# A change to a kernel

A Trainium2 kernel in raw Bass. Each change is traced through the code before it is run; then its result is given, and at the end why.

## The inputs

From the reference program:

~~~python
D_MODEL = 1024
BATCH = 1
SEQ = 512
DEPTH = 2
EXPAND = 2
D_INNER = EXPAND * D_MODEL
N_MEM = 256
EPS = 1e-6
NEG = -1e30
BIG = 1e30
POOL_WINDOWS = (2, 4, 8, 16)
POOL_WIDTH = 3 * D_INNER // 8
POOL_GROUP = POOL_WIDTH // len(POOL_WINDOWS)
RET_HEADS = 4
RET_DK = 128
RET_DV = 192
RET_CHUNK = 128
ROPE_BASE = 10000.0
MEM_HEADS = 4
MEM_DH = 128
MEM_WIDTH = MEM_HEADS * MEM_DH
NSA_HEADS = 12
NSA_KV = 2
NSA_HPG = NSA_HEADS // NSA_KV
NSA_DH = 128
CMP_BLOCK = 32
CMP_STRIDE = 16
CMP_HIDDEN = 256
SLC_BLOCK = 64
SLC_TOPK = 8
WINDOW = 512
NSA_QBLOCK = 32
REL_BUCKETS = 32
REL_MAX_DIST = 128
EVEN_SPLITS = (POOL_WIDTH, RET_HEADS * RET_DK, RET_HEADS * RET_DK, RET_HEADS * RET_DV, MEM_WIDTH, D_INNER)
ODD_SPLITS = (NSA_HEADS * NSA_DH,) + (NSA_KV * NSA_DH,) * 6 + (3 * NSA_HEADS, MEM_WIDTH, D_INNER)
EVEN_COLS = sum(EVEN_SPLITS)
ODD_COLS = sum(ODD_SPLITS)
DEPTH_2 = 1
FOURIER_WIDTH = D_MODEL // 2
FOURIER_GROUPS = 4
SSM_WIDTH = D_MODEL // 2
SSM_GROUP_CH = 16
def setup_inputs(seed=0):
    out = dict(first_inputs(seed))
    for name, value in second_inputs(seed + 1).items():
        if name != "x":
            out[name + "_2"] = value
    return out
def setup_inputs(seed=0):
    import zlib
    import numpy as np
    out = dict(_drawn_inputs(seed))
    spreads = {}
    factors = {'mem_norm_g': 5.456,
     'od_cmp_pe': 2.803,
     'od_cmp_b1': 46.024,
     'mix_norm_g_2': 2.912,
     'ssm_A_re_2': 64.0,
     'router_group_b_2': 15.666,
     'router_expert_b_2': 20.141,
     'final_norm_g_2': 8.107,
     'ssm_B_re_2': 2.764,
     'ssm_B_im_2': 2.688,
     'ssm_C_re_2': 2.878,
     'ssm_C_im_2': 2.97,
     'ffn_norm_g_2': 4.013}
    for name, (base, spread) in spreads.items():
        noise = np.random.default_rng([zlib.crc32(name.encode()), seed]).standard_normal(out[name].shape)
        drawn = base * np.exp(spread * noise) if base else spread * noise
        out[name] = __import__('jax').numpy.asarray(drawn.astype(out[name].dtype))
    for name, factor in factors.items():
        out[name] = (out[name] * factor).astype(out[name].dtype)
    return out
~~~

## The kernel

This version passes the check below. Parts that the changes do not touch are left out, as marked.

~~~python
from contextlib import ExitStack, contextmanager
import numpy as np
import concourse.bass as bass
from concourse import mybir
ALU = mybir.AluOpType
ACT = mybir.ActivationFunctionType
AX_X = mybir.AxisListType.X
F32 = mybir.dt.float32
F32R = mybir.dt.float32r
I32 = mybir.dt.int32
U32 = mybir.dt.uint32
P = 128
S = 512
NT = S // P
D = 1024
KD = D // P
EPS = 1e-6
BIG = 1e30
POOL_W, N_WIN = 768, 4
WINDOWS = (2, 4, 8, 16)
PG = POOL_W // N_WIN
PH = PG // 2
RH, RDK, RDV = 4, 128, 192
MH, MDH, N_MEM = 4, 128, 256
# ... lines 25 to 27 left out
NH, NKV, DH = 12, 2, 128
# ... lines 29 to 34 left out
GP = SG // 2
# ... lines 36 to 38 left out
DE = 512
KE = DE // P
SLOTS = 64
# ... lines 42 to 44 left out
SLOT = 4096
RING, NRING = 0, 3
# ... lines 47 to 49 left out
U0 = Y0 + 8192
Z0 = U0 + 8192
# ... lines 52 to 55 left out
def shape_constants():
# ... lines 57 to 70 left out
    band = []
# ... lines 72 to 102 left out
def view(k, off, *shape):
    n = int(np.prod(shape))
    ap = [t[:, off - lo:off - lo + n] for lo, hi, t in k.mem if lo <= off and off + n <= hi][0]
    if len(shape) == 2:
        return ap.rearrange("p (a b) -> p a b", a=shape[0])
    if len(shape) == 3:
        return ap.rearrange("p (a b c) -> p a b c", a=shape[0], b=shape[1])
    if len(shape) == 4:
        return ap.rearrange("p (a b c d) -> p a b c d", a=shape[0], b=shape[1], c=shape[2])
    return ap
def rounded(k, name, off, a, b):
    home = k.nc.alloc_sbuf_tensor_at(name, [P, a * b], F32R, offset=k.base + 4 * off).ap()
# ... lines 115 to 126 left out
        self.sem, self.n = sem, 0
    def inc(self, ins, by=1):
# ... lines 129 to 156 left out
        self.ps = ctx.enter_context(nc.psum_tensor("ps", [P, 8, 512], F32))
# ... lines 158 to 167 left out
        self.misc = C0 + 256
    def lasting_sem(self, name):
        return self.ctx.enter_context(self.nc.semaphore(name))
    def sem(self, name):
        s = self.nc.alloc_semaphore(name)
        self.phase_sems.append(s)
        return s
# ... lines 175 to 190 left out
    def link(self, eng, ins, which=None):
        c = which or self.dve_step
        c.inc(ins)
        eng.wait_ge(c.sem, c.n)
    def slot(self, n):
        return RING + ((n + (n >= 4)) % NRING) * SLOT
def weight_chunks(k):
    d = k.d
    w = []
    def cols(phase, src, lo, n):
# ... lines 201 to 227 left out
        use = PHASES.index(k.chunks[n][0])
# ... lines 229 to 243 left out
        self.i, self.n, self.what, self.col, self.width, self.turned, self.t = i, n, what, col, width, turned, t
        self.last, self.done, self.evac, self.place = last, done, evac, place
        self.bank = i % 8
# ... lines 247 to 249 left out
    for c, (what, lo, n, turned) in enumerate(table):
# ... lines 251 to 293 left out
        self.what, self.col, self.width, self.turned, self.t = what, col, width, turned, t
        self.evac, self.place, self.bank = evac, place, 4 * (block % 2) + t
class SplitProjection:
    def __init__(self, k, name, table, src, on_act=(), after=None):
        self.k, self.after = k, after
# ... lines 299 to 303 left out
        for n, (what, lo, w, turned) in enumerate(self.table):
# ... lines 305 to 312 left out
        self.loaded = [k.sem(f"{name}_piece_loaded{i}") for i in range(2)]
# ... lines 314 to 325 left out
    def sync(self, sp, begun=0):
# ... lines 327 to 332 left out
    def scalar_split(self, act, n):
        if n < len(self.table):
            act.wait_ge(self.loaded[n % 2], 16 * (n // 2 + 1))
            if n >= 2:
                act.wait_ge(self.group_done, self.upto[n - 2])
            elif self.after:
                act.wait_ge(self.after.group_done, self.after.upto[n - 2])
            act.copy(self.part(n, 0), self.raw(n)).then_inc(self.high, 1)
    def vector_split(self, dve, n):
        if n < len(self.table):
            dve.wait_ge(self.high, n + 1)
            dve.tensor_tensor(self.part(n, 1), self.raw(n), self.part(n, 0).bitcast(F32),
                              ALU.subtract).then_inc(self.low, 1)
# ... lines 346 to 378 left out
class Norm:
# ... lines 380 to 384 left out
        self.sd = k.stat[:, stat + 2 * T:stat + 3 * T]
        self.rs = k.stat[:, stat + 3 * T:stat + 4 * T]
        self.squared, self.mean, self.root = k.sem(name + "_squared"), k.sem(name + "_mean"), k.sem(name + "_root")
        self.normed, self.turned, self.ready = k.sem(name + "_normed"), k.sem(name + "_turned"), k.sem(name + "_uT")
        self.low = k.sem(name + "_low_ready")
        self.prior = prior
    def scalar_sums(self, act, loaded=None):
        for m in range(self.T):
# ... lines 393 to 396 left out
            ins = act.activation(self.scratch, self.src[:, m, :], ACT.Square, accum_out=self.ss[:, m:m + 1])
# ... lines 398 to 410 left out
    def tensor_turn(self, pe, normed=None):
        if normed is None:
            pe.wait_ge(self.normed, self.T)
        for kk in range(KD):
# ... lines 415 to 424 left out
    def scalar_high(self, act):
        for kk in range(KD):
            act.wait_ge(self.turned, kk + 1)
            act.activation(self.k.u_parts[:, 0, kk, :], self.k.ps[:, kk, :], ACT.Copy,
                           scale=self.gT[:, kk:kk + 1]).then_inc(self.ready, 1)
    def vector_low(self, dve):
        for kk in range(KD):
# ... lines 432 to 435 left out
    def scalar_out(self, act):
        for kk in range(KD):
            act.wait_ge(self.turned, (kk | 1) + 1)
            act.activation(self.uT[:, kk, :], self.turned_to(kk), ACT.Copy,
                           scale=self.gT[:, kk:kk + 1]).then_inc(self.ready, 1)
# ... lines 441 to 445 left out
        self.normed = [view(k, Y0 + 2048 * i + 1024, D) for i in range(2)]
        self.gains = [view(k, Y0 + 2048 * (2 + i) + 1024, D) for i in range(len(gains))]
        self.ss, self.sd, self.rs = ([k.stat[:, 12 * i + 4 * j:12 * i + 4 * j + 4] for i in range(2)] for j in range(3))
# ... lines 449 to 600 left out
def mem_in(k):
# ... lines 602 to 607 left out
    k.mv = [view(k, Z0 + 10240, MT, 512), view(k, Z0 + 12288, MT, 512)]
    const_loaded, ident_loaded, gain_loaded = (k.sem(n) for n in ("const_loaded", "ident_loaded", "gain_loaded"))
    pp = Prep(k)
    table, hot, tab = view(k, Y0 + 2048, NH), view(k, Y0 + 2064, 2048), view(k, Y0 + 4112, 2048)
# ... lines 612 to 618 left out
    with k.block() as block:
# ... lines 620 to 715 left out
        def _(dve):
# ... lines 717 to 725 left out
            def take_read_out():
                for i in range(4):
                    dve.wait_ge(pp.c_T, i + 1)
                    by_half = k.ps[:, (7, 0, 1, 2)[i], :].rearrange("p (q a c) -> p q a c", a=2, c=SC)
                    for a in range(2):
                        half = slice(SN * a, SN * (a + 1))
                        ins = dve.tensor_scalar(pp.CT[half, i // 2, GP * (i % 2):GP * (i % 2 + 1), :], by_half[half, :, a, :],
# ... lines 733 to 812 left out
def even_in(k):
    nc, d = k.nc, k.d
    x_nat = view(k, H0, NT, D)
    za = view(k, H0, NT, POOL_W)
    rq, rk = view(k, Z0, NT, 512), view(k, Z0 + 2048, NT, 512)
    rv = view(k, Z0 + 4096, NT, RH * RDV)
# ... lines 819 to 832 left out
    with k.block() as block:
# ... lines 834 to 868 left out
        def _(act):
            turn.scalar_high(act)
            pr.scalar_split(act, 0)
            for g in pr.groups:
                if g.t == 0:
                    pr.scalar_split(act, g.n + 1)
                if g.t == 0 and g.part and 1 <= g.block <= 4:
                    s, bank = g.block - 1, 4 * ((g.block + 1) % 2)
                    for i in range(4):
# ... lines 878 to 880 left out
                        act.copy(W1[i // 2][:, i % 2, :], k.ps[:, bank + i, :]).then_inc(w_out, 1)
# ... lines 882 to 891 left out
        def _(dve):
# ... lines 893 to 895 left out
            for g in pr.groups:
# ... lines 897 to 902 left out
                if g.what in ("rq", "rk"):
                    dve.wait_ge(pr.emptied["dve"], g.place - 1)
                    tab = 0 if g.what == "rq" else 2
# ... lines 906 to 915 left out
                    ins = dve.tensor_tensor(o[:, :, 64:128], o[:, :, 64:128], tmp, ALU.add)
                elif g.what == "xq":
                    ins = dve.tensor_scalar(k.xqT[:, g.col // P + g.t, :], bank, -(MDH ** -0.5), None, ALU.mult)
                else:
                    dst = za if g.what == "za" else rv
                    ins = dve.tensor_copy(dst[:, g.t, g.col:g.col + g.width], bank)
                ins.then_inc(pr.emptied["dve"], 1)
class MemAttention:
    def __init__(self, k, name, layer, xqT, scratch, stat):
        self.k, self.mk, self.mv, self.xqT = k, k.mk[layer], k.mv[layer], xqT
# ... lines 926 to 929 left out
        self.scored, self.low, self.exped, self.turned, self.copied, self.mixed, self.stored = (
            k.sem(f"{name}_{n}") for n in ("scored", "low", "exped", "turned", "copied", "mixed", "stored"))
        self.steps = [(h, t) for h in range(MH) for t in range(NT)]
    def tensor(self, pe, guest=None):
        k, n = self.k, len(self.steps)
        for u in range(n + 3):
            if guest:
                guest(u)
            if u < n:
# ... lines 939 to 941 left out
                pe.matmul(k.ps[:, u % 2, 0:N_MEM], self.xqT[:, h, t * P:(t + 1) * P], self.mk[:, h, :],
                          start=True, stop=True).then_inc(self.scored, 1)
            if 2 <= u < n + 2:
                v = u - 2
                pe.wait_ge(self.exped, v + 1)
                if v >= 2:
                    pe.wait_ge(self.copied, v - 1)
# ... lines 949 to 952 left out
            if u >= 3:
                v = u - 3
                h = self.steps[v][0]
                pe.wait_ge(self.copied, v + 1)
                if v >= 2:
                    pe.wait_ge(self.stored, v - 1)
# ... lines 959 to 961 left out
                mm.then_inc(self.mixed, 1)
    def scalar(self, act, guest=None):
        for u in range(len(self.steps) + 3):
# ... lines 965 to 971 left out
            if u >= 4:
                act.wait_ge(self.stored, u - 3)
            act.activation(self.p[:, u % 3, :], self.k.ps[:, u % 2, 0:N_MEM], ACT.Exp, scale=-1.0,
                           bias=self.st[:, u % 4, 0:1], accum_out=self.st[:, u % 4, 1:2]).then_inc(self.exped, 1)
    def vector(self, dve, guest=None):
        k, n = self.k, len(self.steps)
        for u in range(n + 3):
            if guest:
                guest(u)
            if u < n:
                dve.wait_ge(self.scored, u + 1)
# ... lines 983 to 985 left out
            if 2 <= u < n + 2:
                v = u - 2
                dve.wait_ge(self.turned, v + 1)
                if v >= 2:
                    dve.wait_ge(self.mixed, v - 1)
                dve.tensor_copy(self.pT[:, v % 2, :, :], k.ps[:, 2 + v % 2, 0:N_MEM]
                                .rearrange("p (m q) -> p m q", m=MT)).then_inc(self.copied, 1)
            if u >= 3:
                v = u - 3
                h, t = self.steps[v]
                dve.wait_ge(self.mixed, v + 1)
                k.link(dve, dve.reciprocal(self.st[:, v % 4, 2:3], self.st[:, v % 4, 1:2]))
                ys = self.y[:, t, 1536 + h * MDH:1536 + (h + 1) * MDH]
                dve.scalar_tensor_tensor(out=ys, in0=k.ps[:, 4 + v % 2, 0:MDH], scalar=self.st[:, v % 4, 2:3],
                                         in1=ys, op0=ALU.mult, op1=ALU.mult).then_inc(self.stored, 1)
def even_mix(k):
    nc, d = k.nc, k.d
    za = view(k, H0, NT, POOL_W)
    rq, rk = view(k, Z0, NT, 512), view(k, Z0 + 2048, NT, 512)
    rv = view(k, Z0 + 4096, NT, RH * RDV)
    rqT, rkT = view(k, U0, RH, S), view(k, U0 + 2048, RH, S)
    decay = view(k, U0 + 4096, RH, S)
    att = view(k, Z0, 2, NT, S)
    pooled = [view(k, U0 + 7168, 2, S), view(k, H0 + 3072, 2, S)]
# ... lines 1010 to 1034 stand in the diff
        @block.tensor
        def _(pe):
            for i in range(2 * RH):
                src = rq if i % 2 == 0 else rk
# ... lines 1039 to 1155 stand in the diff
    PA, PD = view(k, PREP, 2, 2 * GP, L + 1), view(k, PREP + 576, 2, 2 * GP, L + 1)
    CT = view(k, PREP + 1152, 2, 2 * GP, SC)
    tmpV = view(k, PREP + 2176, GP // 4, L + 1, SC)
    V = view(k, V0, 2 * 2, GP, (L + 1) * SC)
    pool.dma_start(view(k, PREP, 1152), k.keep_dram[:, 0:1152]).then_inc(loaded, 16)
    pool.dma_start(view(k, PREP + 1152, 1024), k.ct_dram).then_inc(loaded, 16)
    pool.wait_ge(loaded, 32)
    for dr in range(2):
        pw = (PA, PD)[dr]
        for q4 in range(4):
            q = slice(GP * dr + 4 * q4, GP * dr + 4 * q4 + 4)
# ... lines 1167 to 1175 left out
            k.link(pool, pool.tensor_tensor(o_im, o_im, tmpV, ALU.subtract), step)
def out_projection(k, name, h_dram, spill, gains, loaded_ahead, split_ahead, table=False):
# ... lines 1178 to 1181 left out
    turned, high, low, loaded, added, spilled = (
        k.sem(f"{name}_{n}") for n in ("turned", "y_high", "y_low", "h_loaded", "added", "spilled"))
# ... lines 1184 to 1193 left out
    with k.block() as block:
# ... lines 1195 to 1200 left out
        def _(pool):
            pool.dma_start(h, h_dram.rearrange("(m p) n -> p m n", p=P)).then_inc(loaded, 16)
# ... lines 1203 to 1234 left out
        def _(act):
            for n in range(KI // HALF):
                if n >= split_ahead:
                    pr.scalar_split(act, n)
                for kk in range(HALF * n, HALF * (n + 1)):
                    act.wait_ge(turned, kk + 1)
                    act.copy(parts[kk // KD][:, 0, kk % KD, :], k.ps[:, turned_bank(kk), :]).then_inc(high, 1)
# ... lines 1242 to 1248 left out
        def _(dve):
            for n in range(KI // HALF):
                if n >= split_ahead:
                    pr.vector_split(dve, n)
                for kk in range(HALF * n, HALF * (n + 1)):
                    dve.wait_ge(high, kk + 1)
                    dve.tensor_tensor(parts[kk // KD][:, 1, kk % KD, :], k.ps[:, turned_bank(kk), :],
                                      parts[kk // KD][:, 0, kk % KD, :].bitcast(F32), ALU.subtract).then_inc(low, 1)
            dve.wait_ge(loaded, 16)
            dve.memset(tail.eps, EPS).then_inc(tail.eps_set, 1)
# ... lines 1259 to 1268 left out
def odd_in(k):
# ... lines 1270 to 1295 left out
    with k.block() as block:
# ... lines 1297 to 1367 left out
        def _(act):
            for g in pr.groups:
# ... lines 1370 to 1386 left out
                if g.what == "vwgl":
                    act.copy(k.vw[:, g.t, :], bank[:, 0:256])
                    ins = act.activation(k.gsig[:, g.t, :], bank[:, 256:292], ACT.Sigmoid)
                else:
                    ins = act.activation(y[:, g.t, g.col:g.col + g.width], bank, ACT.Silu)
                ins.then_inc(pr.emptied["act"], 1)
        @block.vector
        def _(dve):
            for g in pr.groups:
# ... lines 1396 to 1402 left out
                if g.t == 0 and g.part and FIRST <= g.block < TURN:
                    r, bank = g.block - FIRST, 4 * ((g.block + 1) % 2)
                    dve.wait_ge(sum_mm, r + 1)
                    for kv in range(2):
                        s = k.ps[tokens[kv], bank, 0:CMP_HID]
                        if r:
                            dve.wait_ge(sum_out, r)
                            ins = dve.tensor_tensor(raw[tokens[kv]], raw[tokens[kv]], s, ALU.add)
                        else:
                            ins = dve.tensor_copy(raw[tokens[kv]], s)
# ... lines 1413 to 1427 left out
                if g.what == "q":
                    ins = dve.tensor_scalar(k.qT[:, g.col // P + g.t, :], bank, -(DH ** -0.5), None, ALU.mult)
                elif g.what == "xq":
                    ins = dve.tensor_scalar(k.xqT[:, g.col // P + g.t, :], bank, -(MDH ** -0.5), None, ALU.mult)
                elif g.what == "kcvc":
                    for half in range(2):
                        dst = k.kc2[:, g.t // NKV, half, g.t % NKV, :].rearrange("p (j l) -> p j l", l=16)
                        ins = dve.tensor_tensor(dst, bank.rearrange("p (j l) -> p j l", l=16),
                                                spread(k.posT[:, g.t // NKV, half, :], 1, S // 16), ALU.add)
                elif g.turned:
                    ins = dve.tensor_copy({"ks": k.ksT, "kw": k.kwT}[g.what][:, g.t, :], bank)
                else:
                    ins = dve.tensor_copy(k.vs[:, g.t, :], bank)
                ins.then_inc(pr.emptied["dve"], 1)
def nsa(k):
# ... lines 1443 to 1465 left out
    scored, low, exped, turned, cop_a, cop_v, mixed, stored = (
# ... lines 1467 to 1477 left out
    with k.block() as block:
# ... lines 1479 to 1618 left out
        def _(dve):
# ... lines 1620 to 1630 left out
            def scale(t):
# ... lines 1632 to 1646 left out
            for u in range(n + 3):
# ... lines 1648 to 1666 left out
                if u >= 3:
# ... lines 1668 to 1677 left out
                    ys = y[:, t, h * DH:(h + 1) * DH]
# ... lines 1679 to 1952 left out
class SplitOut:
# ... lines 1954 to 1959 left out
    def scalar(self, act, n):
        wait_chunk(self.k, act, self.first + n)
        for j in range(4):
            at = slice(2 * j, 2 * j + 2)
            act.copy(self.parts[n][0][:, at, :], self.raw[n][:, at, :]).then_inc(self.high[n], 1)
    def vector(self, dve, n, j):
        at = slice(2 * j, 2 * j + 2)
        dve.wait_ge(self.high[n], j + 1)
        dve.tensor_tensor(self.parts[n][1][:, at, :], self.raw[n][:, at, :], self.parts[n][0][:, at, :].bitcast(F32),
                          ALU.subtract).then_inc(self.low[n], 1)
def mix_mid(k):
    nc, d = k.nc, k.d
    ys, gyT = view(k, H0, NT, 512), view(k, H0 + 2048, 4, S)
# ... lines 1973 to 1992 left out
    with k.block() as block:
        @block.sync
        def _(sp):
            sp.dma_start(ys, k.ys_dram.rearrange("(m p) n -> p m n", p=P)).then_inc(ys_in, 16)
# ... lines 1997 to 2048 left out
        def _(act):
            act.wait_ge(k.four_joined, 1)
            act.copy(ft[0], k.FT).then_inc(ft_high, 1)
            k.last_sums(act)
            wait_chunk(k, act, first)
            for kk in range(4):
                act.copy(w4[0][:, kk, :], raw[0][:, kk, :]).then_inc(w4_high, 1)
            wait_chunk(k, act, first + 1)
            act.copy(w5[0], raw[1]).then_inc(w5_high, 1)
# ... lines 2058 to 2060 left out
            for c in range(4):
                act.wait_ge(gy_ok, c + 1)
                act.copy(gy[0][:, c, :], gyT[:, c, :]).then_inc(gy_high, 1)
            wait_chunk(k, act, first + 2)
            for kk in range(4):
                act.copy(w6[0][:, kk, :], raw[2][:, kk, :]).then_inc(w6_high, 1)
            for c in range(4):
# ... lines 2068 to 2070 left out
                act.copy(sg[0][:, c, :], sgT[:, c, :]).then_inc(sg_high, 1)
            k.split_out.scalar(act, 0)
        @block.vector
        def _(dve):
# ... lines 2075 to 2089 left out
            dve.tensor_tensor(w5[1], raw[1], w5[0].bitcast(F32), ALU.subtract).then_inc(w5_low, 1)
# ... lines 2091 to 2111 left out
            for b, (m, n) in enumerate(blocks):
# ... lines 2113 to 2121 left out
                dve.tensor_tensor(dst, dst, tmp[:, b % 2, :], ALU.add).then_inc(p_ok, 1)
                if b % 2:
                    k.split_out.vector(dve, 0, b // 2)
            dve.wait_ge(p_ok, 8)
HOMES = (Y0, Y0 + SLOT, N0, U0, U0 + SLOT, RING + 2 * SLOT, RING, RING + SLOT, H0)
N_HOMES = len(HOMES)
def expert_source(k, e, i):
# ... lines 2129 to 2135 stand in the diff
    return EPG * (FOUR * half + s) + j
def part_at(i, r):
    return 6 * (i // 2) + (2 * (i % 2) + r if r < 2 else 4 + i % 2)
def expert_view(k, n):
    shape = (KD, DE) if n % 6 < 4 else (2, 2, D)
# ... lines 2141 to 2147 stand in the diff
def on_pool(n):
    return n >= N_HOMES and (n - N_HOMES) % 6 >= 4
def part_sem(k, n):
    if on_pool(n):
        at = n - N_HOMES
        return k.late_loaded[2 * (at // 6 % 2) + at % 6 - 4], sum(on_pool(i) for i in range(n % 12, n + 1, 12))
    return k.part_loaded[n % N_HOMES], sum(not on_pool(i) for i in range(n % N_HOMES, n + 1, N_HOMES))
def wait_expert_part(k, eng, n):
    sem, count = part_sem(k, n)
    eng.wait_ge(sem, 16 * count)
def mix_out(k):
# ... lines 2159 to 2161 left out
    hT = [view(k, o, KD, P) for o in (Z0 + 9216, k.misc)]
# ... lines 2163 to 2177 left out
    before = view(k, R0 + 744, P)
# ... lines 2179 to 2188 left out
    ss, sd, rs, eps = (k.stat[:, 4 * i:4 * i + 4] for i in range(4))
    first = first_chunk(k, "mix_out")
    k.x3_stored = k.lasting_sem("x3_stored")
    k.part_loaded = [k.lasting_sem(f"expert_part_loaded{i}") for i in range(N_HOMES)]
# ... lines 2193 to 2203 left out
    with k.block() as block:
        @block.sync
        def _(sp):
            sp.dma_start(h, k.h_dram[1].rearrange("(m p) n -> p m n", p=P)).then_inc(h_in, 16)
            sp.dma_start(gain, d["ffn_norm_g_2"].to_broadcast([P, D])).then_inc(small, 16)
# ... lines 2209 to 2212 left out
            sp.dma_start(br[:, 0:EG], d["router_group_b_2"].to_broadcast([P, EG])).then_inc(small, 16)
            sp.dma_start(br[:, EG:], d["router_expert_b_2"].to_broadcast([P, NE])).then_inc(small, 16)
# ... lines 2215 to 2327 left out
        def _(act):
            for kk in range(KD):
                act.wait_ge(m_T, kk + 1)
                act.copy(mT_high[:, kk, :], k.ps[:, kk, :]).then_inc(m_a, 1)
# ... lines 2332 to 2353 left out
        def _(dve):
# ... lines 2355 to 2368 left out
            def norm(m):
                dve.wait_ge(rooted, m + 1)
                k.link(dve, dve.reciprocal(rs[:, m:m + 1], sd[:, m:m + 1]))
                dve.scalar_tensor_tensor(out=hn[:, m, :, :].rearrange("p k c -> p c k"),
                                         in0=h[:, m, :].rearrange("p (c k) -> p c k", k=KD), scalar=rs[:, m:m + 1],
                                         in1=gain.rearrange("p (c k) -> p c k", k=KD), op0=ALU.mult, op1=ALU.mult
                                         ).then_inc(gained, 1)
            def low(m):
                dve.wait_ge(hn_high, m + 1)
                dve.tensor_tensor(k.hn_parts[:, 1, m, :, :], hn[:, m, :, :],
                                  k.hn_parts[:, 0, m, :, :].bitcast(F32), ALU.subtract).then_inc(hn_low, 1)
# ... lines 2380 to 2409 left out
            dve.memset(eps, EPS).then_inc(eps_set, 1)
# ... lines 2411 to 2445 left out
            dve.tensor_tensor(eg, lg[:, :, 0:EG], spread(tops[:, :, 0], 2, EG), ALU.subtract).then_inc(ge_ok, 1)
            dve.tensor_tensor(sm[:, 3, :], tops_e[:, :, 1], tops_e[:, :, 0], ALU.subtract).then_inc(ex_in, 1)
            dve.wait_ge(ge_out, 1)
            k.link(dve, dve.tensor_reduce(sm[:, 4, :], eg, AX_X, ALU.add))
class Route:
# ... lines 2451 to 2466 left out
    def weights(self, dve):
# ... lines 2468 to 2492 left out
STORES = 2
def moe(k):
    nc, ps = k.nc, k.ps
# ... lines 2496 to 2507 left out
    stored = [k.sem(f"moe_stored{i}") for i in range(STORES)]
# ... lines 2509 to 2511 left out
    with k.block() as block:
# ... lines 2513 to 2522 left out
        def _(pool):
            for e in range(n_pairs):
# ... lines 2525 to 2532 left out
                pool.indirect_dma_start(k.y_dram, bass.IndirectOffsetOnAxis(ap=k.slot_row[:, e:e + 1].bitcast(U32), axis=0),
                                        yn[:, e % STORES, :], None, bounds_check=2 * S - 1, oob_is_err=False
                                        ).then_inc(stored[e % STORES], 16)
            last.gpsimd(pool)
        @block.tensor
        def _(pe):
# ... lines 2539 to 2557 left out
                    for m in range(NT):
                        mm = pe.matmul(ps[:, PLACE, 2 * i:2 * i + 2], picks[:, q % 2, m, P * i:P * (i + 1)],
                                       k.slot_table[:, :, m, expert_at(FOUR * q)], start=m == 0, stop=m == NT - 1)
                mm.then_inc(place_mm, 1)
            def hidden(e, bank, w, done):
                x = xT[:, e // FOUR % 2, :, SLOTS * (e % FOUR):SLOTS * (e % FOUR + 1)]
                for kk in range(KD):
# ... lines 2565 to 2572 stand in the diff
                    mm = pe.matmul(ps[:, ROWS, 0:NE], k.ones, k.M[:, m, :], start=m == 0, stop=m == NT - 1)
                mm.then_inc(k.count_done, 1)
            def result(pair):
                if pair == 0:
                    pe.wait_ge(count_out, 1)
                pe.wait_ge(aT_ready, 2 * pair + 2)
                if pair:
# ... lines 2580 to 2583 left out
                for c in range(2):
                    for h in range(2):
                        for j in range(2):
                            for i in range(2):
                                mm = pe.matmul(ps[SLOTS * i:SLOTS * (i + 1), ROWS + c, :],
                                               aT[:, i, j, SLOTS * h:SLOTS * (h + 1)], w[i][:, h, j, 512 * c:512 * (c + 1)],
# ... lines 2590 to 2619 left out
        def _(act):
            def rows(pair):
                act.wait_ge(y_done, pair + 1)
                if pair >= STORES:
                    act.wait_ge(stored[pair % STORES], 16 * (pair // STORES))
                for c in range(2):
                    act.copy(yn[:, pair % STORES, 512 * c:512 * (c + 1)], ps[:, ROWS + c, :]).then_inc(rows_ready, 1)
# ... lines 2627 to 2688 left out
class MoreBlocks:
    def __init__(self, k, y_done, rows_ready, stored):
# ... lines 2691 to 2706 left out
        self.homes = [view(k, RING + SLOT * i, *((KD, DE) if i < 2 else (KE, D))) for i in range(3)]
        (self.listed, self.loaded, self.picked, self.x_done, self.x_ready, self.gu_done, self.silu_done, self.a_ready,
         self.y_done, self.y_ready, self.turned, self.rows_ready, self.stored, self.placed) = (
            k.sem("more_" + n) for n in
            ("listed", "loaded", "picked", "x_done", "x_ready", "hidden_done", "silu_done", "a_ready", "y_done",
             "y_ready", "turned", "rows_ready", "stored", "placed"))
# ... lines 2713 to 2725 left out
    def sync(self, sp):
        d = self.k.d
        def step(b):
            since(sp, self.y_done, b)
            e = sp.value_load(self.ids[0:1, bass.ds(b, 1)].bitcast(I32), min_val=0, max_val=NE - 1)
            for i, w in enumerate((d["expert_w_gate_2"], d["expert_w_up_2"], d["expert_w_down_2"])):
                if i < 2:
# ... lines 2733 to 2741 stand in the diff
        self.if_any(sp, body)
    def vector(self, dve):
        k, ps, table, prod, ids, base, upto = self.k, self.k.ps, self.table, self.prod, self.ids, self.base, self.upto
        list_step, number, want, want0 = self.list_step, self.number, self.want, self.want0
        def tt(o, a, b, op):
            k.link(dve, dve.tensor_tensor(o, a, b, op), list_step)
        def step(b):
            e = dve.value_load(ids[0:1, bass.ds(b, 1)].bitcast(I32), min_val=0, max_val=NE - 1)
            since(dve, self.x_done, b)
            dve.tensor_copy(want0, k.rk[:, :, bass.ds(e, 1)].rearrange("p t o -> p (t o)")).then_inc(self.picked, 1)
            dve.tensor_copy(self.place, k.slot_table[:, :, :, bass.ds(e, 1)].rearrange("p i t o -> p i (t o)"))
            dve.wait_ge(self.picked, 3 * b + 1)
            dve.tensor_scalar(want, want0, base[:, bass.ds(b, 1)], None, ALU.subtract).then_inc(self.picked, 1)
            dve.wait_ge(self.picked, 3 * b + 2)
            dve.tensor_tensor(self.pick, spread(k.iota1, 1, NT), spread(want, 2, SLOTS), ALU.is_equal
# ... lines 2757 to 2759 left out
            since(dve, self.stored, 16 * b)
            of = ps[0:SLOTS, 7, 0:2]
# ... lines 2762 to 2764 left out
            dve.tensor_tensor(self.to[0:SLOTS].bitcast(U32), self.at[0:SLOTS], of[:, 0:1], ALU.add).then_inc(self.placed, 1)
            dve.wait_ge(self.silu_done, b + 1)
            dve.tensor_tensor(self.aT, self.sg, ps[:, 1, KE * SLOTS:], ALU.mult).then_inc(self.a_ready, 1)
            dve.wait_ge(self.y_done, b + 1)
            dve.tensor_copy(self.yT, ps[:, 2, :]).then_inc(self.y_ready, 1)
        def body():
# ... lines 2771 to 2778 left out
            tt(base, number, base, ALU.subtract)
            k.link(dve, dve.tensor_scalar(base, base, 1.0, float(SLOTS), ALU.add, ALU.mult), list_step)
# ... lines 2781 to 2784 left out
    def tensor(self, pe):
        k, ps, homes, xT, aT, yT = self.k, self.k.ps, self.homes, self.xT, self.aT, self.yT
        def step(b):
            pe.wait_ge(self.picked, 3 * b + 3)
            for kk in range(KD):
                for m in range(NT):
                    for part in range(2):
                        pe.matmul(ps[:, 0, SLOTS * kk:SLOTS * (kk + 1)], k.hn_parts[:, part, m, kk, :],
                                  self.pick[:, m, :], start=m + part == 0, stop=m == NT - 1 and part == 1)
            for m in range(NT):
                mm = pe.matmul(ps[0:SLOTS, 7, 0:2], self.pick[:, m, :], self.place[:, :, m], start=m == 0, stop=m == NT - 1)
            mm.then_inc(self.x_done, 1)
            pe.wait_ge(self.x_ready, b + 1)
            pe.wait_ge(self.loaded, 48 * b + 48)
# ... lines 2799 to 2805 stand in the diff
                                       start=kk == 0, stop=kk == KD - 1)
            mm.then_inc(self.gu_done, 1)
            pe.wait_ge(self.a_ready, b + 1)
            w = homes[2]
            for kk in range(KD):
                for f in range(KE):
                    mm = pe.matmul(ps[:, 2, SLOTS * kk:SLOTS * (kk + 1)], w[:, f, kk * P:(kk + 1) * P],
                                   aT[:, SLOTS * f:SLOTS * (f + 1)], start=f == 0, stop=f == KE - 1)
# ... lines 2814 to 2816 left out
            for kk in range(KD):
                tr = pe.matmul(ps[0:SLOTS, 5 + kk // 4, P * (kk % 4):P * (kk % 4 + 1)],
                               yT[:, SLOTS * kk:SLOTS * (kk + 1)], k.ident, start=True, stop=True)
            tr.then_inc(self.turned, 1)
        self.if_any(pe, lambda: self.blocks(pe, step))
    def scalar(self, act):
        k, ps, yn = self.k, self.k.ps, self.yn
        def step(b):
            act.wait_ge(self.gu_done, b + 1)
            act.activation(self.sg, ps[:, 1, 0:KE * SLOTS], ACT.Silu).then_inc(self.silu_done, 1)
            act.wait_ge(self.turned, b + 1)
            since(act, self.stored, 16 * b)
            act.copy(yn[0:SLOTS], ps[0:SLOTS, 5:7, :].rearrange("p b n -> p (b n)")).then_inc(self.rows_ready, 1)
        self.if_any(act, lambda: self.blocks(act, step))
    def gpsimd(self, pool):
        k = self.k
        def step(b):
            pool.wait_ge(self.placed, 2 * b + 2)
            pool.wait_ge(self.rows_ready, b + 1)
            pool.indirect_dma_start(k.y_dram, bass.IndirectOffsetOnAxis(ap=self.to[0:SLOTS].bitcast(U32), axis=0),
                                    self.yn[0:SLOTS], None, bounds_check=2 * S - 1, oob_is_err=False
                                    ).then_inc(self.stored, 16)
        def body():
            for b in range(XB):
                step(b)
            pool.wait_ge(self.stored, 16 * XB)
        self.if_any(pool, body)
class Finish:
    def __init__(self, k, more):
# ... lines 2846 to 2850 left out
        self.ss, self.sd, self.rs, self.eps, self.dummy = s[:, 0:4], s[:, 4:8], s[:, 8:12], s[:, 12:13], s[:, 13:14]
        self.loaded = [k.sem(f"last_loaded{i}") for i in range(2 * NT)]
# ... lines 2853 to 2858 left out
    def sync(self, sp):
# ... lines 2860 to 2869 left out
        for m in range(NT):
            for c in range(2):
                sp.dma_start(self.rows[c][:, m, :], y[:, c, m, :]).then_inc(self.loaded[2 * m + c], 16)
# ... lines 2873 to 2890 left out
    def vector(self, dve):
        k, x3 = self.k, self.x3
        def scale(m):
# ... lines 2894 to 2900 left out
        dve.memset(self.eps, EPS).then_inc(self.eps_set, 1)
        dve.wait_ge(self.x_in, 16)
        for m in range(NT):
            for c in range(2):
                dve.wait_ge(self.loaded[2 * m + c], 16)
# ... lines 2906 to 2919 left out
        k.ys_dram = nc.dram_tensor("ys", (S, 512), F32, kind="Internal").ap()
# ... lines 2921 to 2964 left out
~~~

## The check

Each version is built for the chip and then run in the instruction-level simulator with its race detector on. The run must end, and the outputs must be finite and agree with the reference within bounds. A version can fail by a data race, a semaphore race, a deadlock, NaN or inf, wrong values, a read of memory that it has not written, or a refusal by the build. The simulator fills memory that was never written with NaN and refuses most reads of bytes that still belong to an earlier tile.

## Change 1, to the kernel above

~~~diff
--- before.py
+++ after.py
@@ -1010,25 +1010,30 @@
     band = view(k, Z0 + 13312, N_WIN * 3, P)
     pool_w = view(k, Z0 + 14848, N_WIN, 2, PG)
     pscale = view(k, Z0 + 16384, POOL_W)
-    ln = view(k, k.misc + 1024, 2, RDV)
     bn = view(k, k.misc + 1408, 2, NT, 6)
     mv = view(k, k.misc + 1456, 2, NT, 2)
     sd = view(k, k.misc + 1472, 2, NT, 3)
     ptmp = view(k, U0 + 6144, 2, PG)
     y = view(k, Y0, NT, D_IN)
     ma = MemAttention(k, "mem_e", 0, k.xqT, k.misc, k.misc + 1536)
-    tab, turned, copied_a, copied_v, scored, decayed, mixed, ln_in, ln_root, ln_out = (
-        k.sem("ret_" + n) for n in ("tables", "turned", "copied_act", "copied_dve", "scored", "decayed", "mixed",
-                                    "moments", "root", "normed"))
-    pool_in, pooled_by, pool_mm, pool_out = (k.sem("pool_" + n) for n in ("banded", "copied", "mixed", "stored"))
+    decay_in, turned, copied_a, copied_v, scored, decayed, mixed, ln_in, ln_root, ln_taken, ln_inverse = (
+        k.sem("ret_" + n) for n in ("decay", "turned", "copied_act", "copied_dve", "scored", "decayed", "mixed",
+                                    "moments", "root", "centred", "inverse"))
+    band_in, pool_w_in, pscale_in, pool_in, pooled_by, pool_mm, pool_out = (
+        k.sem("pool_" + n) for n in ("band", "weights", "scale", "banded", "copied", "mixed", "stored"))
+    score_at = [k.ps[:, 0, :], k.ps[:, 1, 0:384], k.ps[:, 2, 0:256], k.ps[:, 1, 384:512]]
+    score_order = (1, 3, 0, 2)
+    halves = [(b, (t % 2) * RDV) for b in (0, 1) for t in range(2)]
+    mix_at = [k.ps[:, 4 + b, o:o + RDV] for b, o in halves]
+    pool_at = [k.ps[:, 6 + b, o:o + PG] for b, o in halves]
     k.out_pr = ahead = SplitProjection(k, "even_out", column_blocks(("h", 0, D, 512, False)), d["ev_w_out"][0])
     with k.block() as block:
         @block.sync
         def _(sp):
-            sp.dma_start(view(k, U0 + 4096, 2048), d["decay"]).then_inc(tab, 16)
-            sp.dma_start(view(k, Z0 + 13312, 1536), d["band"]).then_inc(tab, 16)
-            sp.dma_start(pool_w[0:PH], d["ev_pool_w"][0].rearrange("g (h c) n -> c g h n", h=2)).then_inc(tab, 16)
-            sp.dma_start(pscale, d["ev_pool_scale"].to_broadcast([P, POOL_W])).then_inc(tab, 16)
+            sp.dma_start(view(k, U0 + 4096, 2048), d["decay"]).then_inc(decay_in, 16)
+            sp.dma_start(view(k, Z0 + 13312, 1536), d["band"]).then_inc(band_in, 16)
+            sp.dma_start(pool_w[0:PH], d["ev_pool_w"][0].rearrange("g (h c) n -> c g h n", h=2)).then_inc(pool_w_in, 16)
+            sp.dma_start(pscale, d["ev_pool_scale"].to_broadcast([P, POOL_W])).then_inc(pscale_in, 16)
             load_weights(k, sp, "even_mix")
             for n in range(2):
                 ahead.begin(sp, n)
@@ -1039,117 +1044,135 @@
                 for m in range(NT):
                     t = pe.transpose(k.ps[:, i, m * P:(m + 1) * P], src[:, m, (i // 2) * P:(i // 2 + 1) * P], k.ident)
                 t.then_inc(turned, 1)
-            pe.wait_ge(copied_a, RH)
-            pe.wait_ge(copied_v, RH)
-            for h in range(RH + 1):
-                if h < RH:
-                    for kt in range(NT):
-                        if h:
-                            pe.wait_ge(decayed, NT * (h - 1) + kt + 1)
-                        pe.matmul(k.ps[:, kt, kt * P:S], rkT[:, h, kt * P:(kt + 1) * P], rqT[:, h, kt * P:S],
-                                  start=True, stop=True).then_inc(scored, 1)
-                if h:
-                    g = h - 1
-                    pe.wait_ge(decayed, NT * (g + 1))
-                    if g >= 2:
-                        pe.wait_ge(ln_out, g - 1)
-                    for t in range(NT):
-                        bank = 4 + 2 * (g % 2) + t // 2
-                        o = (t % 2) * RDV
-                        for kt in range(t + 1):
-                            mm = pe.matmul(k.ps[:, bank, o:o + RDV], att[:, g % 2, kt, t * P:(t + 1) * P],
-                                           rv[:, kt, g * RDV:(g + 1) * RDV], start=kt == 0, stop=kt == t)
-                    mm.then_inc(mixed, 1)
-            pe.wait_ge(ln_out, RH)
-            pe.wait_ge(tab, 16 * 4)
-            for g in range(N_WIN):
-                for c in range(2):
-                    i = 2 * g + c
-                    if i >= 2:
-                        pe.wait_ge(pooled_by, i - 1)
-                    for t in range(NT):
-                        o = k.ps[0:PH, i % 2, t * P:(t + 1) * P]
-                        ch = slice(i * PH, (i + 1) * PH)
-                        if t:
-                            pe.matmul(o, za[:, t - 1, ch], band[:, 3 * g + 2, :], start=True, stop=False)
-                        mm = pe.matmul(o, za[:, t, ch], band[:, 3 * g + (t > 0), :], start=t == 0, stop=True)
-                    mm.then_inc(pool_in, 1)
+            def score(h):
+                if h == 0:
+                    pe.wait_ge(copied_a, 2)
+                    pe.wait_ge(copied_v, 1)
+                for i, kt in enumerate(score_order):
+                    if h:
+                        pe.wait_ge(decayed, NT * (h - 1) + max(i + 1, 2))
+                    pe.matmul(score_at[kt], rkT[:, h, kt * P:(kt + 1) * P], rqT[:, h, kt * P:S],
+                              start=True, stop=True).then_inc(scored, 1)
+            def mix(h):
+                pe.wait_ge(decayed, NT * (h + 1))
+                if h == 0:
+                    pe.wait_ge(copied_a, RH)
+                    pe.wait_ge(copied_v, RH)
+                else:
+                    pe.wait_ge(ln_taken, h)
                 for t in range(NT):
-                    u = NT * g + t
-                    pe.wait_ge(pooled_by, 2 * g + 2)
-                    if u >= 4:
-                        pe.wait_ge(pool_out, u - 3)
+                    for kt in range(t + 1):
+                        mm = pe.matmul(mix_at[t], att[:, h % 2, kt, t * P:(t + 1) * P],
+                                       rv[:, kt, h * RDV:(h + 1) * RDV], start=kt == 0, stop=kt == t)
+                mm.then_inc(mixed, 1)
+            def pool_band(i):
+                if i == 0:
+                    pe.wait_ge(band_in, 16)
+                    pe.wait_ge(copied_v, 2)
+                else:
+                    pe.wait_ge(pooled_by, i)
+                for t in range(NT):
+                    o = k.ps[0:PH, 3, t * P:(t + 1) * P]
+                    ch = slice(i * PH, (i + 1) * PH)
+                    if t:
+                        pe.matmul(o, za[:, t - 1, ch], band[:, 3 * (i // 2) + 2, :], start=True, stop=False)
+                    mm = pe.matmul(o, za[:, t, ch], band[:, 3 * (i // 2) + (t > 0), :], start=t == 0, stop=True)
+                mm.then_inc(pool_in, 1)
+            def pool_mix(g):
+                if g == 0:
+                    pe.wait_ge(pool_w_in, 16)
+                pe.wait_ge(pooled_by, 2 * g + 2)
+                for t in range(NT):
+                    if g:
+                        pe.wait_ge(pool_out, NT * (g - 1) + 2 * (t // 2) + 2)
                     for c in range(2):
-                        mm = pe.matmul(k.ps[:, 2 + u % 4, 0:PG], pooled[g % 2][0:PH, c, t * P:(t + 1) * P],
-                                       pool_w[0:PH, g, c, :], start=c == 0, stop=c == 1)
+                        mm = pe.matmul(pool_at[t], pooled[g % 2][0:PH, c, t * P:(t + 1) * P], pool_w[0:PH, g, c, :],
+                                       start=c == 0, stop=c == 1)
                     mm.then_inc(pool_mm, 1)
-            pe.wait_ge(pool_out, N_WIN * NT)
+            score(0)
+            for h in range(RH):
+                pool_band(2 * h)
+                mix(h)
+                pool_band(2 * h + 1)
+                if h < RH - 1:
+                    score(h + 1)
+                pool_mix(h)
+            pe.wait_ge(ln_taken, RH)
             ma.tensor(pe)
         @block.scalar
         def _(act):
             for h in range(RH):
                 act.wait_ge(turned, 2 * h + 1)
                 act.copy(rqT[:, h, :], k.ps[:, 2 * h, :]).then_inc(copied_a, 1)
-            for h in range(RH):
-                act.wait_ge(ln_in, h + 1)
-                act.activation(sd[:, h % 2, :, 1], sd[:, h % 2, :, 0], ACT.Sqrt).then_inc(ln_root, 1)
-                if 1 <= h <= 2:
-                    ahead.scalar_split(act, h - 1)
-            for i in range(2 * N_WIN):
+            def take_band(i):
                 act.wait_ge(pool_in, i + 1)
                 if i >= 4:
                     act.wait_ge(pool_mm, NT * (i // 2 - 1))
-                act.copy(pooled[(i // 2) % 2][0:PH, i % 2, :], k.ps[0:PH, i % 2, :]).then_inc(pooled_by, 1)
+                act.copy(pooled[(i // 2) % 2][0:PH, i % 2, :], k.ps[0:PH, 3, :]).then_inc(pooled_by, 1)
+            for h in range(RH):
+                take_band(2 * h)
+                take_band(2 * h + 1)
+                act.wait_ge(ln_in, h + 1)
+                act.activation(sd[:, h % 2, :, 1], sd[:, h % 2, :, 0], ACT.Sqrt).then_inc(ln_root, 1)
+                act.wait_ge(ln_taken, h + 1)
+                act.wait_ge(ln_inverse, h + 1)
+                for t in range(NT):
+                    ys = y[:, t, POOL_W + h * RDV:POOL_W + (h + 1) * RDV]
+                    act.activation(ys, ys, ACT.Copy, scale=sd[:, h % 2, t, 2:3])
+                if h < 2:
+                    ahead.scalar_split(act, h)
             ma.scalar(act)
         @block.vector
         def _(dve):
             for h in range(RH):
                 dve.wait_ge(turned, 2 * h + 2)
                 dve.tensor_copy(rkT[:, h, :], k.ps[:, 2 * h + 1, :]).then_inc(copied_v, 1)
-            dve.wait_ge(tab, 16 * 4)
-            dve.wait_ge(turned, 2 * RH)
-            for h in range(RH + 1):
-                if h < RH:
-                    for kt in range(NT):
-                        dve.wait_ge(scored, NT * h + kt + 1)
-                        if h >= 2 and kt == 0:
-                            dve.wait_ge(mixed, h - 1)
-                        dve.tensor_tensor(att[:, h % 2, kt, kt * P:S], k.ps[:, kt, kt * P:S],
-                                          decay[:, h, 0:S - kt * P], ALU.mult).then_inc(decayed, 1)
-                if h:
-                    g = h - 1
-                    dve.wait_ge(mixed, h)
-                    o = [k.ps[:, 4 + 2 * (g % 2) + t // 2, (t % 2) * RDV:(t % 2 + 1) * RDV] for t in range(NT)]
-                    for t in range(NT):
-                        ins = dve.bn_stats(bn[:, g % 2, t, :], o[t])
-                    k.link(dve, ins)
-                    for t in range(NT):
-                        ins = dve.bn_aggr(mv[:, g % 2, t, :], bn[:, g % 2, t, :])
-                    k.link(dve, ins)
-                    dve.tensor_scalar(sd[:, g % 2, :, 0], mv[:, g % 2, :, 1], EPS, None, ALU.add).then_inc(ln_in, 1)
-                    dve.wait_ge(ln_root, g + 1)
-                    k.link(dve, dve.reciprocal(sd[:, g % 2, :, 2], sd[:, g % 2, :, 1]))
-                    for t in range(NT):
-                        ys = y[:, t, POOL_W + g * RDV:POOL_W + (g + 1) * RDV]
-                        k.link(dve, dve.tensor_scalar(ln[:, t % 2, :], o[t], mv[:, g % 2, t, 0:1],
-                                                      sd[:, g % 2, t, 2:3], ALU.subtract, ALU.mult))
-                        ins = dve.tensor_tensor(ys, ys, ln[:, t % 2, :], ALU.mult)
-                        if t < NT - 1:
-                            k.link(dve, ins)
-                    ins.then_inc(ln_out, 1)
-                    dve.wait_ge(ln_out, g + 1)
-            for g in range(N_WIN):
+            def decay_by(h):
+                if h == 0:
+                    dve.wait_ge(decay_in, 16)
+                    dve.wait_ge(turned, 2 * RH)
+                if h >= 2:
+                    dve.wait_ge(mixed, h - 1)
+                for i, kt in enumerate(score_order):
+                    dve.wait_ge(scored, NT * h + max(i + 1, 2))
+                    dve.tensor_tensor(att[:, h % 2, kt, kt * P:S], score_at[kt], decay[:, h, 0:S - kt * P], ALU.mult
+                                      ).then_inc(decayed, 1)
+            def norm(h):
+                dve.wait_ge(mixed, h + 1)
+                for t in range(NT):
+                    ins = dve.bn_stats(bn[:, h % 2, t, :], mix_at[t])
+                k.link(dve, ins)
+                for t in range(NT):
+                    ins = dve.bn_aggr(mv[:, h % 2, t, :], bn[:, h % 2, t, :])
+                k.link(dve, ins)
+                dve.tensor_scalar(sd[:, h % 2, :, 0], mv[:, h % 2, :, 1], EPS, None, ALU.add).then_inc(ln_in, 1)
+                for t in range(NT):
+                    ys = y[:, t, POOL_W + h * RDV:POOL_W + (h + 1) * RDV]
+                    ins = dve.scalar_tensor_tensor(out=ys, in0=mix_at[t], scalar=mv[:, h % 2, t, 0:1], in1=ys,
+                                                   op0=ALU.subtract, op1=ALU.mult)
+                ins.then_inc(ln_taken, 1)
+                dve.wait_ge(ln_root, h + 1)
+                dve.reciprocal(sd[:, h % 2, :, 2], sd[:, h % 2, :, 1]).then_inc(ln_inverse, 1)
+            def pool_gate(g):
+                if g == 0:
+                    dve.wait_ge(pscale_in, 16)
                 for t in range(NT):
                     u = NT * g + t
-                    dve.wait_ge(pool_mm, u + 1)
+                    dve.wait_ge(pool_mm, 2 * (u // 2) + 2)
                     if u >= 2:
                         dve.wait_ge(pool_out, u - 1)
                     ys = y[:, t, g * PG:(g + 1) * PG]
-                    k.link(dve, dve.tensor_tensor(ptmp[:, u % 2, :], k.ps[:, 2 + u % 4, 0:PG],
-                                                  pscale[:, g * PG:(g + 1) * PG], ALU.mult))
+                    k.link(dve, dve.tensor_tensor(ptmp[:, u % 2, :], pool_at[t], pscale[:, g * PG:(g + 1) * PG],
+                                                  ALU.mult))
                     dve.tensor_tensor(ys, ys, ptmp[:, u % 2, :], ALU.mult).then_inc(pool_out, 1)
-                if 1 <= g <= 2:
-                    ahead.vector_split(dve, g - 1)
+            decay_by(0)
+            for h in range(RH):
+                norm(h)
+                if h < RH - 1:
+                    decay_by(h + 1)
+                pool_gate(h)
+                if h < 2:
+                    ahead.vector_split(dve, h)
             ma.vector(dve)
 V0 = Z0 + 8192
 def read_out_table(k, pool, loaded, step):
@@ -2129,7 +2152,7 @@
     w = (k.d["expert_w_gate_2"], k.d["expert_w_up_2"], k.d["expert_w_down_2"])[i][0, e]
     if i < 2:
         return w.rearrange("(p k) n -> p (k n)", p=P)
-    return w.rearrange("(h p j) n -> p h (j n)", h=2, p=P)
+    return w.rearrange("(p f) n -> p (f n)", p=P)
 def expert_at(i):
     q, s = divmod(i, FOUR)
     j, half = divmod(q, 2)
@@ -2141,7 +2164,7 @@
     return view(k, HOMES[n % N_HOMES], *shape)
 def load_expert_part(k, eng, n):
     pair, r = divmod(n, 6)
-    home = view(k, HOMES[n % N_HOMES], SLOT) if r < 4 else view(k, HOMES[n % N_HOMES], 2, 2 * D)
+    home = view(k, HOMES[n % N_HOMES], SLOT)
     sem, _ = part_sem(k, n)
     source = expert_source(k, expert_at(2 * pair + r // 2), r % 2) if r < 4 else expert_source(k, expert_at(2 * pair + r - 4), 2)
     eng.dma_start(home, source).then_inc(sem, 16)
@@ -2565,8 +2588,9 @@
                     if done is gate_done and e == 0:
                         pe.wait_ge(k.first_taken, kk // 2 + 1)
                     for h in range(2):
-                        mm = pe.matmul(ps[SLOTS * h:SLOTS * (h + 1), bank, 0:256], x[:, kk, :],
-                                       w[:, kk, 256 * h:256 * (h + 1)], start=kk == 0, stop=kk == KD - 1)
+                        mm = pe.matmul(ps[SLOTS * h:SLOTS * (h + 1), bank, 0:256].rearrange("s (c j) -> s c j", j=2),
+                                       x[:, kk, :], w[:, kk, :].rearrange("p (c h j) -> p h c j", h=2, j=2)[:, h],
+                                       start=kk == 0, stop=kk == KD - 1)
                 mm.then_inc(done, 1)
             def count():
                 for m in range(NT):
@@ -2733,9 +2757,8 @@
                     sp.dma_start(self.homes[i].rearrange("p k n -> p (k n)"),
                                  w[0][bass.ds(e, 1)].rearrange("e (p k) n -> p (e k n)", p=P)).then_inc(self.loaded, 16)
                 else:
-                    sp.dma_start(self.homes[i].rearrange("p (h j) n -> p h (j n)", h=2),
-                                 w[0][bass.ds(e, 1)].rearrange("e (h p j) n -> p (e h) (j n)", h=2, p=P)
-                                 ).then_inc(self.loaded, 16)
+                    sp.dma_start(self.homes[i].rearrange("p f n -> p (f n)"),
+                                 w[0][bass.ds(e, 1)].rearrange("e (p f) n -> p (e f n)", p=P)).then_inc(self.loaded, 16)
         def body():
             sp.wait_ge(self.listed, 1)
             self.blocks(sp, step)
@@ -2799,7 +2822,7 @@
             for i in range(2):
                 w = homes[i]
                 for f in range(KE):
-                    cols = slice(256 * (f // 2) + f % 2, 256 * (f // 2 + 1), 2)
+                    cols = slice(f, DE, KE)
                     o = KE * SLOTS * i + SLOTS * f
                     for kk in range(KD):
                         mm = pe.matmul(ps[:, 1, o:o + SLOTS], w[:, kk, cols], xT[:, kk, :],
~~~

### Trace

**Step 1. Hunks in order.**
- `even_mix` setup: drops `ln`. Splits `tab` into `decay_in`, `band_in`, `pool_w_in`, `pscale_in`. Replaces `ln_out` with `ln_taken` and `ln_inverse`. Adds `score_at` (banks 0, 1, 2), `mix_at` (banks 4, 5) and `pool_at` (banks 6, 7); four loads get one semaphore each.
- Tensor queue: interleaves `score`, `mix`, `pool_band` (bank 3) and `pool_mix`; a shorter wait stands before `ma.tensor`.
- Scalar queue: `take_band` is interleaved, and `ys` is scaled by `sd[..., 2:3]` in place.
- Vector queue: `decay_by`, `norm` with `scalar_tensor_tensor`, `pool_gate`.
- `expert_source` and `load_expert_part`: down weight rows become `(p f)`, home flat.
- `hidden`: columns are picked as `(c h j)`.
- `MoreBlocks.sync` and `tensor`: row order `(p f)`, `cols = slice(f, DE, KE)`.

**Step 2. Are banks 0 to 7 free of the transposes when reused?** Transpose i goes to bank i. The Scalar copies read banks 0, 2, 4, 6 and the Vector copies read 1, 3, 5, 7. `score(0)` waits `copied_a` 2 (banks 0, 2) and `copied_v` 1 (bank 1), which also covers rqT and rkT of head 0. `pool_band(0)` waits `copied_v` 2, so bank 3 has been read. `mix(0)` waits for 4 and 4, which frees 4 to 7, and `pool_mix(0)` and `score(1)` come later on that queue. Every bank is released.

**Step 3. Bank 1 now holds two score blocks.** The order is kt 1, 3, 0, 2: columns 0:384 and 384:512 of bank 1, then bank 0, then bank 2. Could Vector read bank 1 while the second block is being written? `dve.wait_ge(scored, NT * h + max(i + 1, 2))` gives 2, 2, 3, 4 for head 0, so both blocks have landed. In the other direction, `score(1)` waits `decayed` 2, 2, 3, 4, and `score(3)` waits 10, 10, 11, 12. Neither side enters bank 1 early. The second `start=True` clears bits of the first block, but each block is a single matmul, so no partial sum is lost; the Trainium skill's PSUM page says bits are cleared, not data.

**Step 4. `att` and the decay table.** `att` covers Z0 to Z0+4096, the bytes of rq and rk. `decay_by(0)` waits `turned` 8 and `decay_in` 16. Head 2 overwrites half 0 after `mixed` 1, and head 3 overwrites half 1 after `mixed` 2. `mix(h)` waits `decayed` 4(h+1). Sound.

**Step 5. Banks 4 and 5 are no longer doubled.** t = 0..3 go to (4,0), (4,192), (5,0), (5,192); groups in a bank run one after another. `norm(h)` waits `mixed` h+1, which follows the last t. `mix(h)` waits `ln_taken` h, put on the fourth `scalar_tensor_tensor`; earlier Vector reads precede it on a FIFO queue. `mix(1)` therefore cannot meet `bn_stats` of head 0.

**Step 6. Norm arithmetic and small buffers.** `bn_stats`, then link, then `bn_aggr`, then link; mv is visible before it is used as a scalar. ys becomes (o - mean) times gate, then Scalar multiplies by 1/sd: the same product. The operands are one PSUM tensor, one SBUF tensor and a pointer scalar, all legal. Does Scalar read ys or `sd[..., 2]` early? It waits both `ln_taken` and `ln_inverse` h+1.

Reuse at head 2: Vector writes `sd[:, 0, :, 0]` after having waited `ln_root` 1, so the old Sqrt has read it. Sqrt of head 2 overwrites slot 1 after Scalar waited `ln_inverse` 1. The reciprocal of head 2 overwrites slot 2 only after `ln_root` 3, an increment that follows the head-0 scaling activations on the strict-FIFO Scalar queue. mv reuse follows `mixed` 2, which lies behind `ln_taken` 1. The scaling activations carry no increment of their own; no later instruction in this block touches those columns (768 to 1535), since memory attention starts at 1536. The next reader is in another block. The implementation of `k.block` is left out; nothing printed makes the exit weaker for Scalar.

**Step 7. Pool band and pooled buffers.** Bank 3: `pool_band(i)` waits `pooled_by` i, and Scalar waits `pool_in` i+1. `take_band(4)` overwrites `pooled[0]` after `pool_mm` 4, and `take_band(6)` overwrites `pooled[1]` after 8. `pool_mix(g)` waits `pooled_by` 2g+2. `pooled[0]` is at U0+7168..8192, above ptmp's end at U0+6528. `pooled[1]` starts at H0+3072, exactly where za ends. Clear.

**Step 8. Banks 6 and 7.** `pool_gate` waits `pool_mm` 2, 2, 4, 4, then 6, 6, 8, 8, so a bank's pair is complete. `pool_mix(1)` waits `pool_out` 2, 2, 4, 4. ptmp slot u%2 is rewritten after `pool_out` u-1, which is step u-2. No collision appears.

**Step 9. Tables.** Does each consumer have its own load? Vector waits decay and pscale, PE waits band and pool weights, each at 16. The first-use waits precede every later use on that queue. One load per semaphore also removes any mixed count.

**Step 10. Do the queues circle?** PE: score0, band0, mix0, band1 (needs take 0), score1, mix-pool0 (needs take 1). Scalar: take0, take1, root0 (needs norm0, mixed 1), scaling, split 0. Vector: decay0, norm0 (needs root0), decay1, gate0, split 0 (needs Scalar's split 0, which needs only `ln_inverse` 1 and a load). Head 1: band2 needs take 1, mix1 needs `decayed` 8, band3 needs take 2. take4 at head 2 needs `pool_mm` 4, long issued. Head 3: mix3 needs `decayed` 16 from decay_by(3), which needs `mixed` 2. No cycle. `begin` is left out but is issued as before.

**Step 11. Entry to `ma.tensor` without the `pool_out` wait.** It uses banks 0 to 5. Banks 0, 1, 2 are free since `decayed` 16, bank 3 since `pooled_by` 8 in `pool_mix(3)`, and banks 4, 5 since `ln_taken` 4. `pool_gate(3)` may still read 6 and 7, which are not used there. The scratch layout lines are left out; bn, mv and sd keep their offsets, and the removed `ln` only takes a user away.

**Step 12. Earlier splits.** Part placements are left out. Both versions write them while rqT, rkT, att, rv and za are live, and rq/rk are already dead at `ln_taken` 1.

**Step 13. Expert permutation.** Old: hidden column 256h+2p+j against row 256h+2p+j. New: bank column 2c+j of half h holds hidden column 4c+2h+j. The transpose lines are left out, but the old rows required position 2p+j to land at `aT[p, j]`, so aT now holds 4p+2h+j. The down load puts row 4p+f at f, and `w[i][:, h, j, ...]` reads f = 2h+j: row 4p+2h+j. They agree. The moving view is [128, 128, 2] with steps 4 and 1, the output is [64, 128, 2] over 256 contiguous columns; partition comes from dim 0 alone. Flat home is 4096, source 4·1024 = 4096.

**Step 14. `MoreBlocks`.** `slice(f, 512, 4)` gives 128 columns 4p+f; `w[:, f, ...]` holds row 4p+f. For f=3 the last is 511, in range. The dynamic `p (e f n)` source has the form of the gate load and 4096 elements. Consistent.

**Step 15. Weighing.** No fault was found. The riskiest new access is Scalar's in-place scaling of ys; `act.wait_ge(ln_taken, h + 1)` with `act.wait_ge(ln_inverse, h + 1)` closes it. The shared bank 1 is closed by `max(i + 1, 2)` on both sides. What remains is the builder's treatment of the strided moving view, and left-out placements. The forecast is a pass.

Verdict before the run: it passes the check (chance of passing: 87 in 100).

### Result

The version passed the check. It also gave the right result on a Trainium2 chip.

## Why change 1 passed

A near version failed with a data race:

~~~text
PsumBankConflict: PSUM bank conflict (core 0): DVE READ(ps) and the earlier PE WRITE(ps) both use PSUM bank 1, partitions 0-31, and nothing orders them: the earlier instruction is PE instruction #1323 and engine DVE is only synchronized with PE instructions through #1321.
Prior Instruction I-2370 :  PE Matmult out=[dt.float32@ps_set+896:[[4096, 128], [1, 128]]] in=[dt.float32@mem_u_set+384:[[25600, 128], [1, 128]], dt.float32@mem_u_set+2432:[[25600, 128], [1, 128]]] start_tensor_calc=True stop_tensor_calc=True tile_size=(128, 128) tile_position=(0, 0)  update:S[ret_scored]++1
[cut]
~~~

From that version to this one:

~~~diff
--- before.py
+++ after.py
@@ -1023,4 +1023,5 @@
         k.sem("pool_" + n) for n in ("band", "weights", "scale", "banded", "copied", "mixed", "stored"))
     score_at = [k.ps[:, 0, :], k.ps[:, 1, 0:384], k.ps[:, 2, 0:256], k.ps[:, 1, 384:512]]
+    score_order = (1, 3, 0, 2)
     halves = [(b, (t % 2) * RDV) for b in (0, 1) for t in range(2)]
     mix_at = [k.ps[:, 4 + b, o:o + RDV] for b, o in halves]
@@ -1048,7 +1049,7 @@
                     pe.wait_ge(copied_a, 2)
                     pe.wait_ge(copied_v, 1)
-                for kt in range(NT):
+                for i, kt in enumerate(score_order):
                     if h:
-                        pe.wait_ge(decayed, NT * (h - 1) + kt + 1)
+                        pe.wait_ge(decayed, NT * (h - 1) + max(i + 1, 2))
                     pe.matmul(score_at[kt], rkT[:, h, kt * P:(kt + 1) * P], rqT[:, h, kt * P:S],
                               start=True, stop=True).then_inc(scored, 1)
@@ -1084,5 +1085,5 @@
                 for t in range(NT):
                     if g:
-                        pe.wait_ge(pool_out, NT * (g - 1) + t + 1)
+                        pe.wait_ge(pool_out, NT * (g - 1) + 2 * (t // 2) + 2)
                     for c in range(2):
                         mm = pe.matmul(pool_at[t], pooled[g % 2][0:PH, c, t * P:(t + 1) * P], pool_w[0:PH, g, c, :],
@@ -1133,6 +1134,6 @@
                 if h >= 2:
                     dve.wait_ge(mixed, h - 1)
-                for kt in range(NT):
-                    dve.wait_ge(scored, NT * h + kt + 1)
+                for i, kt in enumerate(score_order):
+                    dve.wait_ge(scored, NT * h + max(i + 1, 2))
                     dve.tensor_tensor(att[:, h % 2, kt, kt * P:S], score_at[kt], decay[:, h, 0:S - kt * P], ALU.mult
                                       ).then_inc(decayed, 1)
@@ -1158,5 +1159,5 @@
                 for t in range(NT):
                     u = NT * g + t
-                    dve.wait_ge(pool_mm, u + 1)
+                    dve.wait_ge(pool_mm, 2 * (u // 2) + 2)
                     if u >= 2:
                         dve.wait_ge(pool_out, u - 1)
~~~

The easiest place to break is bank 1, which `score_at` gives to two blocks: columns 0:384 for kt 1 and 384:512 for kt 3. `score_order = (1, 3, 0, 2)` issues them first. `max(i + 1, 2)` makes Vector wait for `scored` 4h+2 before reading either, and makes PE wait for `decayed` 4(h-1)+2 before writing either again.

The near version kept kt order 0, 1, 2, 3, and Vector read kt 1 after `scored` 4h+2, while kt 3 was increment 4h+4. The message shows that write: ps+896 is bank 1, column 384, and the operands at offsets 384 and 2432 from U0 fit head 0, kt 3. Vector was synchronized through #1321 (likely kt 1), and the write is #1323. The Vector read is not printed; likely it is the kt 1 multiply.

The deciding rule is in the message and in the PSUM page: disjoint columns do not help, since the bank and quadrant are what collide.

Banks 6 and 7 hold two `pool_at` blocks each. The near waits `u + 1` and `t + 1` allowed the same overlap (not run as a separate message). The pair-rounded waits close it: Vector waits for `pool_mm` 2, 2, 4, 4 in group 0, and PE waits for `pool_out` 2, 2, 4, 4 before it rewrites the banks in group 1.

The trace in hindsight. Step 3 decided it, with step 8 for banks 6 and 7; both recount correctly.

Step 12 is false for the low parts: "Both versions write them while rqT, rkT, att, rv and za are live". It holds for the first high part, which Scalar wrote between heads in the earlier kernel too. The earlier kernel ran `ahead.vector_split` only in the pooling loop, at g 1 and 2, after PE had passed `pe.wait_ge(ln_out, RH)`; rqT, rkT, att and rv were dead for the low parts. This change writes low parts after `pool_gate(0)`, with mixes still to come. Part placements are left out, so the step could not show that these earlier low writes are safe; the checker pass and correct chip result answer the doubt for this version.

Steps 6 and 10 to 13 also leaned on left-out lines: block exit, `begin`, scratch layout, placements, transposes. The result supports them without showing them.

To carry over. When a change packs two matmul outputs into one PSUM bank and quadrant, check that every write there and every read there by another engine are ordered one way or the other (the reader waits for the write, or the write for the read), counted in issue order and by bank and quadrant rather than by columns.
